# A change to a kernel

A Trainium2 kernel in raw Bass. Each change is traced through the code before it is run; then its result is given, and at the end why.

## The inputs

From the reference program:

~~~python
D_MODEL = 1024
BATCH = 1
SEQ = 256
DEPTH = 2
MLA_HEADS = 8
MLA_NOPE = 64
MLA_ROPE = 32
MLA_V = 64
Q_LORA = 384
KV_LORA = 256
ROPE_BASE = 10000.0
DSA_HEADS = 8
DSA_DIM = 64
IDX_HEADS = 8
IDX_DIM = 32
TOPK_MAX = 256
D_MIX = MLA_HEADS * MLA_V + DSA_HEADS * DSA_DIM
N_EXPERTS = 16
N_GROUPS = 4
EXPERTS_PER_GROUP = N_EXPERTS // N_GROUPS
TOP_K_EXPERTS = 2
GROUP_SCORE_K = 2
D_FF_EXPERT = 512
ALPHA = (2.0 * DEPTH) ** 0.25
BETA = (8.0 * DEPTH) ** -0.25
Q_BLOCK = 128
LN_EPS = 1e-5
RMS_EPS = 1e-6
SPLIT_SIZES = (Q_LORA, KV_LORA, MLA_ROPE, DSA_HEADS * DSA_DIM, DSA_DIM, DSA_DIM,
               IDX_HEADS * IDX_DIM, IDX_DIM, IDX_HEADS)
SPLIT_POINTS = tuple(int(v) for v in np.cumsum(SPLIT_SIZES)[:-1])
IN_COLS = int(sum(SPLIT_SIZES))
DSA_V_START = int(sum(SPLIT_SIZES[:5]))
CTX_LEN = 256
GRID_W = 64
N_EVEN = (DEPTH + 1) // 2
N_ODD = DEPTH // 2
DEEPNORM_ALPHA = (2.0 * DEPTH) ** 0.25
DEEPNORM_BETA = (8.0 * DEPTH) ** -0.25
N_MOD = 9
D_FF = 2816
def setup_inputs(seed=0):
    out = dict(first_inputs(seed))
    for name, value in second_inputs(seed + 1).items():
        if name != "x":
            out[name + "_2"] = value
    return out
def setup_inputs(seed=0):
    import zlib
    import numpy as np
    out = dict(_drawn_inputs(seed))
    spreads = {}
    factors = {'q_norm_g': 8.0,
     'kv_norm_g': 8.0,
     'router_bias': 4.081,
     'ctx_2': 7.544,
     'c_ctx_2': 3.819,
     'ada_b_2': 6.797,
     'gdn_a_log_2': 8.0,
     'gdn_dt_bias_2': 3.738,
     'gdn_out_norm_2': 33.965,
     'cf_dw_bias_2': 8.0,
     'cf_ln_g_2': 34.213,
     'cf_ln_b_2': 32.575,
     'attn_q_norm_2': 24.559,
     'attn_k_norm_2': 29.685}
    for name, (base, spread) in spreads.items():
        noise = np.random.default_rng([zlib.crc32(name.encode()), seed]).standard_normal(out[name].shape)
        drawn = base * np.exp(spread * noise) if base else spread * noise
        out[name] = __import__('jax').numpy.asarray(drawn.astype(out[name].dtype))
    for name, factor in factors.items():
        out[name] = (out[name] * factor).astype(out[name].dtype)
    return out
~~~

## The kernel

This version passes the check below. Parts that the changes do not touch are left out, as marked.

~~~python
from contextlib import ExitStack
import numpy as np
import concourse.bass as bass
from concourse import mybir
F32 = mybir.dt.float32
F32R = mybir.dt.float32r
ALU = mybir.AluOpType
ACT = mybir.ActivationFunctionType
AXX = mybir.AxisListType.X
P = 128
D = 1024
DC = D // P
T = 256
# ... lines 14 to 27 left out
GCONV, CCONV = 5, 31
# ... lines 29 to 64 left out
COLS, NCOLS = columns([(f"{n}{layer}", c) for layer in range(DEPTH) for n, c in PER_LAYER] + [
    ("cond", 2 * DC), ("gconv", 12 * GCONV), ("cconv", CCH * CCONV), ("cbias", CCH), ("clng", CCH), ("clnb", CCH),
    ("qn", 1), ("kn", 1), ("rbias", E_N), ("alog", 2 * GH), ("dtb", 2 * GH), ("outn", GD), ("rw", DC * E_N), ("ln_eps", 1), ("rms_eps", 1)])
CONS, NCONS = columns([
    ("ident", P), ("mean_of", P), ("perm32", P), ("permA", P), ("cos32", T), ("sin32", T), ("cosA", T), ("sinA", T),
    ("causal", TT * T), ("dist", TT * T), ("first4", 4), ("first16", E_N), ("count4", 4), ("rank_base", 4), ("pick", 23), ("tri0", P), ("tri1", P),
    ("lvl0", LEVELS * P), ("lvl1", LEVELS * P), ("fold", 2)])
class Stage:
    def __init__(self, name, base, marks):
        self.name, self.base, self.u0, self.split_units = name, dict(base), None, None
        self.names, self.total, self.seen = {}, {}, {"pe": 0, "act": 0, "dve": 0}
        for eng in ("pe", "act", "dve"):
            m = marks.get(eng, [])
            self.names[eng] = {} if isinstance(m, int) else {n: i + 1 for i, n in enumerate(m)}
            self.total[eng] = (m if isinstance(m, int) else len(m)) + 1
    def unit(self, i):
        return self.u0 + (i if self.split_units is None else self.split_units[i])
    def v(self, eng, name):
        return self.base[eng] + (name if isinstance(name, int) else self.names[eng][name])
    def one(self, eng, name):
        self.seen[eng] += 1
        assert self.names[eng][name] == self.seen[eng], (self.name, eng, name, self.seen[eng])
        return 1
class Chain:
    def __init__(self, eng, step):
        self.eng, self.step, self.n = eng, step, 0
    def __call__(self, ins):
        ins.then_inc(self.step, 1)
        self.n += 1
        self.eng.wait_ge(self.step, self.n)
    def inside(self, i, per_turn):
        c = Chain(self.eng, self.step)
        c.n = self.n + i * per_turn
        return c
def outer(ap, n):
    return ap.unsqueeze(1).broadcast_to([P, n, ap.shape[-1]])
def inner(ap, n):
    return ap.unsqueeze(2).broadcast_to([P, ap.shape[-1], n])
def build(nc, w, out):
    with ExitStack() as ctx:
        def sb(name, shape):
            return ctx.enter_context(nc.sbuf_tensor(name, shape, F32))
        def sem(name):
            return ctx.enter_context(nc.semaphore(name))
        ring = sb("ring", [P, SLOTS, UNIT])
        cols = sb("cols", [P, NCOLS])
        cons = sb("cons", [P, NCONS])
        X = sb("X", [P, DC, N2])
        Y = sb("Y", [P, DC, N2])
        MD = sb("MD", [P, DEPTH, N_MOD, DC, 2])
        condT = sb("condT", [P, DC, 2])
        row = sb("row", [P, 2, N2])
        small = sb("small", [P, 32])
        tmp = sb("tmp", [P, 2, N2])
        def part(memory, name, shape, dt=F32R):
            return memory.enter_context(nc.sbuf_tensor(name, shape, dt))
        with ExitStack() as both_:
            w_hi, w_lo = part(both_, "w_hi", [P, HALVES, D]), part(both_, "w_lo", [P, HALVES, D])
            with ExitStack() as one:
                x_hi, x_lo = part(one, "x_hi", [P, DC, N2]), part(one, "x_lo", [P, DC, N2])
                h_hi, h_lo = part(one, "h_hi", [P, FF_SEGS[0], N2]), part(one, "h_lo", [P, FF_SEGS[0], N2])
            with ExitStack() as other:
                m_hi, m_lo = part(other, "m_hi", [P, DC, T]), part(other, "m_lo", [P, DC, T])
                e_hi, e_lo = part(other, "e_hi", [P, HALVES, T]), part(other, "e_lo", [P, HALVES, T])
                gate_b = part(other, "gate_b", [P, PER_GROUP, T], F32)
        HM = sb("HM", [P, DC, N2])
        AREA = 24000
        area = sb("area", [P, AREA])
# ... lines 133 to 138 stand in the diff
        silu_done, hid_done = sem("silu_done"), sem("hid_done")
        banks_full, banks_read = sem("banks_full"), sem("banks_read")
        xin_done, xhi_done, xlo_done = sem("xin_done"), sem("xhi_done"), sem("xlo_done")
        mod_cond, mod_product, mod_copied = sem("mod_cond"), sem("mod_product"), sem("mod_copied")
        mod_folded, mod_kept, mod_ready = sem("mod_folded"), sem("mod_kept"), sem("mod_ready")
        raw_used, small_silu, small_hid = sem("raw_used"), sem("small_silu"), sem("small_hid")
        back_act, back_dve, slots_in = sem("back_act"), sem("back_dve"), sem("slots_in")
        group_ids = ctx.enter_context(nc.sbuf_tensor("group_ids", [P, GROUPS], mybir.dt.int32))
        def col(name, i=0, n=1):
            a = COLS[name][0] + i
            return cols[:, a:a + n]
        def con(name, a=0, n=None):
            s, c = CONS[name]
            return cons[:, s + a:s + (c if n is None else a + n)]
        ident, mean_of = con("ident"), con("mean_of")
        ones = con("pick", 11, 1).broadcast_to([P, P])
        class Space:
            def __init__(self, at=0, end=AREA, base=area):
                self.at, self.end, self.base = at, end, base
            def take(self, *shape):
                n = int(np.prod(shape))
                v = self.base[:, self.at:self.at + n]
                self.at += n
                assert self.at <= self.end, self.at
                names = "abcd"[:len(shape)]
                if len(shape) > 1:
                    v = v.rearrange(f"p ({' '.join(names)}) -> p {' '.join(names)}", **dict(zip(names, shape)))
                return v
        SQ = Space(4096).take(DC, N2)
        s = Space(11264)
        XG, GS, XT_ = s.take(DC, SLOT_N), s.take(PER_GROUP, SLOT_N), s.take(TT, D)
        S_, ST_, SLOTS_ = s.take(TT, SLOT_N), s.take(len(RANK_SLOTS), T), s.take(SLOT_N)
        HID, R, G, M4 = s.take(HALVES, P), s.take(16, 2 * E_N), s.take(TT, E_N), s.take(16, 16)
        YR = Space(s.at).take(len(RANK_SLOTS), D)
        GB, GBS = s.take(TT * PER_GROUP, P), s.take(TT * PER_GROUP, P)
        s = Space()
        QA, KVA, DQ, IQ, KR = s.take(QC, T), s.take(KVC, T), s.take(4, T), s.take(2, T), s.take(T)
        padded_from = s.at
        IKz, DKz, KRz, KNz = s.take(4, T), s.take(2, T), s.take(4, T), s.take(4, 2, T)
        DVz, Vz = s.take(TT, 2, P), s.take(TT, H, P)
        zero_padded = area[:, padded_from:s.at]
        IW, QN, QR = s.take(TT, H), s.take(4, T), s.take(2, T)
        S1, PT1 = [s.take(2048), s.take(2048)], [s.take(16, P), s.take(16, P)]
        SC, SB, top8 = s.take(TT, 2, T), s.take(H, T), s.take(8)
        OT1 = HM[:, :, 0:T]
        s = Space()
        CI = s.take(12, 2, T + GCONV - 1)
        QKV = s.take(12, N2)
        pair_at = s.at
        GL, VAL = s.take(CCH, 2, T + CCONV - 1), s.take(CCH, N2)
        pair_end = s.at
        SGt = tmp
        Zr, AB, Gg, Bb = s.take(4, 512), s.take(4, 16), s.take(4, 8), s.take(4, 8)
        St, CF = s.take(2, GH * P), s.take(CCH, N2)
        gp = s.take(4, 40)
        small2 = small
        Yf = Y[:].rearrange("p a b -> p (a b)")
        tail_at = s.at
        s = Space()
        rowK, rowV, OR = s.take(4, GH, P), s.take(4, GH, P), s.take(4, GH, P)
        assert s.at <= 12 * 2 * (T + GCONV - 1)
        big = [Y[:].rearrange("p a b -> p (a b)"), HM[:].rearrange("p a b -> p (a b)")]
        half = (pair_end - pair_at) // 2
        def per_direction(d):
            a, b = Space(0, 4096, big[d]), Space(pair_at + d * half, pair_at + (d + 1) * half)
            names = ("gB", "bB", "DEC", "MT", "AT", "XT", "Xi", "R")
            got = {n: a.take(GH, P) for n in names}
            got.update({n: b.take(GH, P) for n in ("Yv", "QS", "ET0", "ET1")})
# ... lines 207 to 222 left out
        def stream(st, tensor, n, first, step, width=UNIT, split=False):
# ... lines 224 to 252 left out
        def moe_stage(name, l):
# ... lines 254 to 256 left out
            for kind, small_, i in MOE_UNITS:
# ... lines 258 to 263 left out
                key = (kind, small_, i)
                done = (raw_used, st.r0 + RAW_AT[key] + 1) if small_ else (lo_done, st.h0 + HALF_AT[key] + 2)
                streams.append((source, UNIT, *done))
            unit_count[0] += len(MOE_UNITS)
            order_at[st.u0] = st
            st.split_units = [MOE_AT[u] for u in MOE_UNITS if u[1] == 0]
            count["h"] += 2 * len(HALF_AT)
            count["c"] += BIG_CHUNKS
            count["b"] += DC
            count["f"] += DC
            count["u"] += len(RAW_AT)
            count["s"] += BIG_CHUNKS * len(RANK_SLOTS)
            count["y"] += len(RANK_SLOTS)
        order_at = {}
        def ffn_stage(name, segments, wu, wd, modulated=None):
            st = stage(name)
            st.segments, st.modulated = segments, modulated
            st.h0, st.c0, st.b0, st.x0, st.k0 = count["h"], count["c"], count["b"], count["x"], count["k"]
            st.f0 = count["f"]
            count["f"] += (DC - 1) * len(segments)
            c, h = 0, st.h0
            for m in segments:
                for tensor, n in ((wu[c:c + m], m), (wd[c // 2:(c + m) // 2], m // 2)):
                    stream(st, tensor, n, h + 2, 2, split=True)
                    h += 2 * n
                c += m
            count.update(h=h, c=st.c0 + c, b=st.b0 + DC * len(segments), x=st.x0 + DC, k=st.k0 + (DC if modulated else 0))
        sites, site_banks, mod_unit_at, sessions = {}, {}, [], []
        def modulation_site(key, n, banks, first_in=None):
            if first_in:
                sessions.append(first_in)
            q0 = len(mod_unit_at)
            sites[key], site_banks[key] = (q0, n, len(sessions)), banks
            for q in range(q0, q0 + n):
                mod_unit_at.append(unit_count[0])
                streams.append((lambda picked, q=q: w["ada"][q // MOD_UNITS][q % MOD_UNITS], UNIT, mod_product, q + 1))
                unit_count[0] += 1
        for l in range(DEPTH):
            n = f"b1.{l}."
            st = stage(n + "in", pe=[f"c{c}" for c in range(14)] + ["rows"], act=[f"c{c}" for c in range(14)] + ["rows"], dve=["zeroed"])
            stream(st, w["w_in"][l], 7, 2, 2)
            stream(st, w["w_in_rows"][l], 1, 15, 1, DC * 72)
            stage(n + "rms", pe=["sums"], act=["sq", "inverse"])
            modulation_site(n + "rms", 2, (4, 5), n + "rms")
            st = stage(n + "up", pe=[f"c{c}" for c in range(10)] + ["rows"], act=[f"c{c}" for c in range(10)] + ["rows"])
            stream(st, w["w_q_up"][l], 2, 3, 3, 3 * QC * P)
            stream(st, w["w_ukv"][l], 1, 11, 1)
            stage(n + "rope", pe=["swapped"])
            modulation_site(n + "rope", 4, (4, 5))
            stage(n + "attend", pe=PE_ORDER1, act=ACT_ORDER1, dve=[x for x in DVE_ORDER1 if x[0] != "s"])
            for u, m in MOD_IN_ATTEND.items():
                modulation_site(f"{n}T{u}", m, (6, 7))
            out_stage(n + "out", w["w_o"][l])
            ln_stage(n + "ln1")
            st = stage(n + "router", pe=["logits", "turn0", "turn1", "counts", "sides", *[f"got{k}" for k in range(DC)], "big", "small"],
                       act=["exp", "turn0", "turn1", "sides", *[f"got{k}" for k in range(DC)], "spread", "big", "small"],
                       dve=["groups", "order", "select", "gates4", "gates"])
            st.x0 = count["x"]
            count["x"] += DC
            moe_stage(n + "moe", l)
            ln_stage(n + "ln2")
        for l in range(DEPTH):
            n = f"b2.{l}."
            ffn_stage(n + "ffn0", FF_SEGS, w["ff_up"][l, 0], w["ff_down"][l, 0], (0, 1))
            ln_stage(n + "ln0")
            if l == 0:
                modulation_site(n + "ln0", 8, (4, 5), n + "ln0")
            stage(n + "mod1")
# ... lines 332 to 338 stand in the diff
                stage(n + "conv", act=["sq", "inverse"], pe=["mean", "var"], dve=["centred", "normed"])
                modulation_site(n + "conv_end", 8, (4, 5), n + "conv")
                stage(n + "l2", pe=["sums"] + [f"spread{c}" for c in range(2 * GH)], act=[f"sq{c}" for c in range(2 * GH)] + ["inverse"],
                      dve=["spread"])
                stage(n + "rows", pe=["k0", "v0", "k1", "v1", "k2", "v2", "k3", "v3"],
                      act=["exp", "k0", "v0", "k1", "v1", "k2", "v2", "k3", "v3"], dve=["dt"])
                for i in range(4):
                    both = lambda *names: [f"{x}.{d}" for x in names for d in range(2)]
                    lv = both("Y0") + [x for j in range(1, LEVELS) for x in both(f"Y{j}", f"Z{j}")]
                    stage(f"{n}scan{i}", pe=both("A", "B") + lv + both("V", "O"),
                          act=both("exp") + both("qs") + both(*[f"Y{j}" for j in range(1, LEVELS)]) + both("vn"),
                          dve=both("inp") + both("dec") + both("mt") + both("at") + both(*[f"X{j}" for j in range(LEVELS)]))
                    modulation_site(f"{n}scan{i}Y", 2, (2, 6))
                stage(n + "merge", pe=["turned"], act=["sq", "inverse"], dve=["sums", "ready"])
                modulation_site(n + "merge", 8, (4, 5))
            else:
                order = [f"q{c}" for c in range(AH)] + [f"k{c}" for c in range(AKV)] + ["v"]
                st = stage(n + "in", pe=order, act=order)
                stream(st, w["attn_in"], 5, 2, 2)
                stream(st, w["attn_v"], 1, 11, 1)
                stage(n + "rms", pe=["sums"] + [f"spread{b}" for b in range(6)], act=[f"sq{b}" for b in range(6)] + ["inverse"],
                      dve=["spread"])
                stage(n + "rope", pe=["swapped"])
                stage(n + "attend", pe=PE_ORDER2, act=ACT_ORDER2, dve=DVE_ORDER2)
            out_stage(n + "out", w["even_out"] if l == 0 else w["attn_out"])
            ln_stage(n + "ln1")
            ffn_stage(n + "ffn1", FF_SEGS, w["ff_up"][l, 1], w["ff_down"][l, 1], (6, 7))
            ln_stage(n + "ln2")
        assert len(mod_unit_at) == DEPTH * MOD_UNITS, len(mod_unit_at)
        def enter(eng, name):
            st = stages[name]
            if st.base["pe"]:
                eng.wait_ge(pe_done, st.base["pe"])
                eng.wait_ge(act_done, st.base["act"])
                eng.wait_ge(dve_done, st.base["dve"])
            return st
        def fl(ap):
            return ap.rearrange("p h k -> p (h k)")
        def fill_ring(sp):
            picked = None
            for u, (source, width, done, value) in enumerate(streams):
                if u in order_at:
                    n = f"b1.{order_at[u].layer}.router"
                    enter(sp, n)
                    sp.dma_start(SLOTS_, w["slots"]).then_inc(slots_in, 16)
                    sp.wait_ge(dve_done, stages[n].v("dve", "order"))
                    picked = [sp.value_load(group_ids[0:1, k:k + 1], min_val=0, max_val=GROUPS - 1) for k in range(GROUPS)]
                if u >= SLOTS:
                    sp.wait_ge(*streams[u - SLOTS][2:])
                sp.dma_start(ring[:, u % SLOTS, 0:width], source(picked)).then_inc(arrived[u % SLOTS], 16)
        def unit_here(pe, u, i=None):
            value = 16 * (u // SLOTS + 1)
            pe.wait_ge(arrived[u % SLOTS], value if i is None else value + 16 * i)
            return ring[:, u % SLOTS, :]
        def dot(pe, dst, pairs):
            for n, (a, b) in enumerate(pairs):
                ins = pe.matmul(dst, a, b, start=(n == 0), stop=(n == len(pairs) - 1))
            return ins
        def three(pe, dst, hi, lo, xh, xl, start, stop):
            pe.matmul(dst, hi, xh, start=start, stop=False, skip_group_check=True)
            pe.matmul(dst, hi, xl, start=False, stop=False, skip_group_check=True)
            return pe.matmul(dst, lo, xh, start=False, stop=stop, skip_group_check=True)
        def split_hi(act, st, j, i):
            u = st.unit(j // 2)
            if j % 2 == 0:
                value = 16 * (u // SLOTS + 1)
                act.wait_ge(arrived[u % SLOTS], value if i is None else value + 16 * i)
            value = st.h0 + j - HALVES + 1
# ... lines 407 to 420 left out
        def ffn_pe(pe, name, n, xh, xl, hh, hl):
# ... lines 422 to 437 left out
            def down(j, f, i, hidden, last):
                hi, lo = half(j, i)
                for at, d in enumerate((4, 5, 6, 7, 0, 1, 2, 3) if hidden else range(DC)):
                    if hidden and d in (0, 2):
                        pe.wait_ge(hid_done, hidden - 1 + d // 2)
                    ins = three(pe, ps[:, d, 0:n], hi[:, d * P:(d + 1) * P], lo[:, d * P:(d + 1) * P],
                                hh[:, f, 0:n], hl[:, f, 0:n], bool(hidden), last)
# ... lines 445 to 479 left out
        def ffn_act(act, name, n, src, xh):
# ... lines 481 to 488 left out
            for m in st.segments:
                def chunk(s_, i):
# ... lines 491 to 495 left out
                    act.activation(row[:, s_ % 2, 0:n], ps[:, 2 * (s_ % 2), 0:n], ACT.Silu).then_inc(silu_done, 1)
# ... lines 497 to 504 left out
        def ffn_dve(dve, link, name, l, n, src, xh, xl, hh, hl, gate):
# ... lines 506 to 513 left out
            for k in range(DC):
                if st.modulated:
                    shift, scale = st.modulated
                    for part_ in range(n // T):
                        c = slice(part_ * T, (part_ + 1) * T)
                        ins = dve.tensor_scalar(Y[:, k, c], X[:, k, c], MD[:, l, scale, k, part_:part_ + 1],
                                                MD[:, l, shift, k, part_:part_ + 1], ALU.mult, ALU.add)
# ... lines 521 to 527 left out
            for seg, m in enumerate(st.segments):
                links = 2
                def chunk(s_, i):
# ... lines 531 to 540 left out
                    chain(dve.tensor_tensor(t, row[:, s_ % 2, 0:n], ps[:, 2 * (s_ % 2) + 1, 0:n], ALU.mult))
                    chain(dve.tensor_copy(hh[:, f, 0:n], t))
                    dve.tensor_tensor(hl[:, f, 0:n], t, hh[:, f, 0:n].bitcast(F32), ALU.subtract).then_inc(hid_done, 1)
# ... lines 544 to 560 left out
                for d in range(DC):
# ... lines 562 to 565 left out
                    for part_ in range(n // T):
                        cc = slice(part_ * T, (part_ + 1) * T)
                        ins = dve.scalar_tensor_tensor(Y[:, d, cc], ps[:, d, cc], MD[:, l, gate, d, part_:part_ + 1],
# ... lines 569 to 609 left out
        def ln_act(act, link, name, n, g, b, follows=None):
# ... lines 611 to 616 left out
            power(act, link, row[:, 0, 0:n], row[:, 1, 0:n], ps[:, 1, 0:n], 1.0, col("ln_eps")).then_inc(act_done, st.one("act", "inverse"))
            for k in range(DC):
                act.wait_ge(dve_done, st.v("dve", f"scaled{k}"))
                act.activation(X[:, k, 0:n], Y[:, k, 0:n], ACT.Identity, scale=col(g, k), bias=col(b, k))
            act.drain().then_inc(act_done, 1)
        def ln_dve(dve, link, name, n, follows=None):
# ... lines 623 to 630 left out
            for k in range(DC):
                dve.tensor_tensor(Y[:, k, 0:n], Y[:, k, 0:n], row[:, 0, 0:n], ALU.mult)\
# ... lines 633 to 791 left out
        def rms1_act(act, link, n):
# ... lines 793 to 796 left out
            act.activation(row[:, 1, 0:T], ps[:, 0, 0:T], ACT.Ln, scale=float(D) / Q_LORA, bias=col("rms_eps"))
            link(act.activation(row[:, 1, T:N2], ps[:, 1, 0:T], ACT.Ln, scale=float(D) / KV_LORA, bias=col("rms_eps")))
            act.activation(row[:, 0, :], row[:, 1, :], ACT.Exp, scale=-0.5).then_inc(act_done, st.one("act", "inverse"))
            act.drain().then_inc(act_done, 1)
        def rms1_dve(dve, link, n, l):
            st = enter(dve, n)
            dve.wait_ge(act_done, st.v("act", "inverse"))
            for k in range(QC):
                dve.scalar_tensor_tensor(QA[:, k, :], QA[:, k, :], col(f"qg{l}", k), row[:, 0, 0:T], ALU.mult, ALU.mult)
            for k in range(KVC):
                dve.scalar_tensor_tensor(KVA[:, k, :], KVA[:, k, :], col(f"kvg{l}", k), row[:, 0, T:N2], ALU.mult, ALU.mult)
# ... lines 808 to 951 left out
        def router_dve(dve, link, n, l):
# ... lines 953 to 963 left out
            link(dve.tensor_tensor(te(2), te(1), outer(col("rbias", 0, E_N), TT), ALU.add))
# ... lines 965 to 989 left out
            key, place, pick_, base = [M4[:, 0, 4 * i:4 * i + 4] for i in range(4)]
            dve.wait_ge(pe_done, st.v("pe", "counts"))
            link(dve.scalar_tensor_tensor(key, ps[:, 6, 0:4], 4.0, con("first4"), ALU.mult, ALU.add))
            link(dve.tensor_tensor(sq(1), outer(key, 4), inner(key, 4), ALU.is_gt))
# ... lines 994 to 1094 left out
        def moe_act(act, n):
# ... lines 1096 to 1099 left out
            for h in range(2 * len(units_)):
                kind, _, c = units_[h // 2]
                if kind == "U" and h % 2 == 0:
# ... lines 1103 to 1105 left out
                    act.activation(row[:, c % 2, 0:T], ps[:, 2 * (c % 2), 0:T], ACT.Silu).then_inc(silu_done, 1)
# ... lines 1107 to 1112 left out
            for i in range(BIG_CHUNKS * len(RANK_SLOTS)):
# ... lines 1114 to 1119 left out
                act.activation(row[:, i % 2, 0:RANK_SLOTS[r]], ps[:, i % 2, 0:RANK_SLOTS[r]], ACT.Silu).then_inc(small_silu, 1)
# ... lines 1121 to 1124 left out
        def moe_dve(dve, link, n):
# ... lines 1126 to 1130 left out
            for h in range(2 * len(units_)):
                kind, _, c = units_[h // 2]
                if kind == "U" and h % 2 == 1:
# ... lines 1134 to 1136 left out
                    link(dve.tensor_tensor(t, row[:, c % 2, 0:T], ps[:, 2 * (c % 2) + 1, 0:T], ALU.mult))
# ... lines 1138 to 1144 left out
            def rows_out(r):
                dve.wait_ge(raw_used, st.r0 + RAW_AT["D", 1, (r + 1) * BIG_CHUNKS // 2 - 1] + 1)
                m = RANK_SLOTS[r]
                dve.tensor_copy(YR[0:m, r, 512:D], ps[0:m, 3, :]).then_inc(back_dve, 1)
            for i in range(BIG_CHUNKS * len(RANK_SLOTS)):
                r = i // BIG_CHUNKS
                a, m = RANK_AT[r], RANK_SLOTS[r]
                dve.wait_ge(small_silu, st.s0 + i + 1)
                t = tmp[:, i % 2, 0:m]
                link(dve.tensor_tensor(t, row[:, i % 2, 0:m], ps[:, i % 2, T:T + m], ALU.mult))
                if i >= HALVES:
                    dve.wait_ge(raw_used, st.r0 + RAW_AT["D", 1, (i - HALVES) // 2] + 1)
                dve.tensor_tensor(HID[:, i % HALVES, 0:m], t, GS[:, i % BIG_CHUNKS // 4, a:a + m], ALU.mult).then_inc(small_hid, 1)
                if r and i % BIG_CHUNKS == 1:
                    rows_out(r - 1)
            rows_out(len(RANK_SLOTS) - 1)
            for d in range(DC):
                dve.wait_ge(banks_full, st.f0 + d // 2 * 2 + 2)
                dve.tensor_tensor(Y[:, d, 0:T], acc(d), Y[:, d, 0:T], ALU.add).then_inc(banks_read, 1)
            dve.drain().then_inc(dve_done, 1)
        cond32 = tmp[:, 0, 0:DC * 32].rearrange("p (k e) -> p k e", k=DC)
        sums = [tmp[:, 0, 256:512], tmp[:, 1, 0:256]]
        def modulation(pe, key, banks):
            q0, n, session = sites[key]
            pe.wait_ge(mod_cond, session)
            if q0:
                pe.wait_ge(mod_kept, list(sites).index(key))
            def product(q):
                wt = unit_here(pe, mod_unit_at[q])
                if q - q0 >= 2:
                    pe.wait_ge(mod_copied, q - 1)
                for r in range(2):
                    for j in range(4):
                        k = 4 * r + j
                        ins = pe.matmul(ps[32 * j:32 * j + 32, banks[(q - q0) % 2], 0:256], cond32[:, k, :], wt[:, k * 256:(k + 1) * 256],
                                        start=r == 0, stop=r == 1, tile_position=(0, 32 * j), skip_group_check=True)
                ins.then_inc(mod_product, 1)
            def folded(q):
                pe.wait_ge(mod_copied, q + 1)
                for c in range(2):
                    at = 256 + 4 * ((q - q0) // 2) + 2 * c
                    ins = pe.matmul(ps[:, banks[(q - q0) % 2], at:at + 2], sums[q % 2][:, c * P:(c + 1) * P], con("fold"),
                                    start=True, stop=True, skip_group_check=True)
                ins.then_inc(mod_folded, 1)
            for q in range(q0, q0 + n):
                product(q)
                if q > q0:
                    folded(q - 1)
            folded(q0 + n - 1)
        def modulation_kept(pe, key):
            pe.wait_ge(mod_kept, list(sites).index(key) + 1)
        def modulation_copies(eng, copy, key):
            q0, n, session = sites[key]
            banks = site_banks[key]
            for q in range(q0, q0 + n):
                eng.wait_ge(mod_product, q + 1)
                if q >= 2:
                    eng.wait_ge(mod_folded, q - 1)
                copy(sums[q % 2], ps[:, banks[(q - q0) % 2], 0:256]).then_inc(mod_copied, 1)
            eng.wait_ge(mod_folded, q0 + n)
            l, u0 = q0 // MOD_UNITS, q0 % MOD_UNITS
            raw = MD[:, l, :, :, :].rearrange("p m k b -> p (m k b)")[:, 4 * u0:4 * (u0 + n)].rearrange("p (i e) -> p i e", e=8)
            for e in range(2):
                ins = copy(raw[:, :, 4 * e:4 * e + 4], ps[:, banks[e], 256:256 + 2 * n].rearrange("p (i e) -> p i e", e=4))
            ins.then_inc(mod_kept, 1)
        def act_copies(act, key):
            modulation_copies(act, lambda out_, in_: act.activation(out_, in_, ACT.Copy), key)
        def modulation_pool(pool):
# ... lines 1213 to 1218 stand in the diff
                    pool.tensor_copy(cond32.rearrange("p k (a b) -> p k a b", b=2), condT[:].unsqueeze(2).broadcast_to([P, DC, 16, 2]))                        .then_inc(mod_cond, 1)
                pool.wait_ge(mod_kept, at + 1)
                l, u0 = q0 // MOD_UNITS, q0 % MOD_UNITS
                a = COLS[f"adab{l}"][0] + 2 * u0
                raw = MD[:, l, :, :, :].rearrange("p m k b -> p (m k) b")[:, 2 * u0:2 * (u0 + n), :]
                pool.tensor_tensor(raw, raw, inner(cols[:, a:a + 2 * n], 2), ALU.add)
                if (q0 + n) % MOD_UNITS == 0:
                    pool.drain()
                    for m in (1, 4, 7):
                        pool.tensor_scalar(MD[:, l, m, :, :], MD[:, l, m, :, :], 1.0, None, ALU.add)
                    for m in (2, 8):
                        pool.tensor_scalar(MD[:, l, m, :, :], MD[:, l, m, :, :], 0.5, None, ALU.mult)
                    pool.drain().then_inc(mod_ready, 1)
        def in2_pe(pe, n):
            st = enter(pe, n)
            for c in range(20):
                wt = unit_here(pe, st.u0 + c // 2)
                if c >= 8:
                    pe.wait_ge(act_done, st.v("act", f"c{c - 8}"))
                o = (c % 2) * D
                dot(pe, ps[:, c % 8, :], [(wt[:, o + k * P:o + (k + 1) * P], HM[:, k, :]) for k in range(DC)])\
                    .then_inc(pe_done, st.one("pe", f"c{c}"))
            wt = unit_here(pe, st.u0 + 10)
            pe.wait_ge(act_done, st.v("act", "c15"))
            for t in range(4):
                ins = dot(pe, ps[:, 4, t * 16:t * 16 + 16], [(HM[:, k, tile(t)], wt[:, k * 16:k * 16 + 16]) for k in range(DC)])
            ins.then_inc(pe_done, st.one("pe", "ab"))
            pe.wait_ge(act_done, st.v("act", "c19"))
            for u in range(2):
                wt = unit_here(pe, st.u0 + 11 + u)
                for t in range(4):
                    for k in range(4):
                        ins = pe.matmul(ps[:, t, :], HM[:, 4 * u + k, tile(t)], wt[:, k * 512:(k + 1) * 512],
                                        start=(u == 0 and k == 0), stop=(u == 1 and k == 3))
            ins.then_inc(pe_done, st.one("pe", "z"))
            pe.drain().then_inc(pe_done, 1)
        def seqs(ap):
            return ap.rearrange("p (s t) -> p s t", s=2)
        def in2_act(act, n):
            st = enter(act, n)
            for i in range(CCH):
                c = 2 * i
                copy_marked(act, st, c, [(VAL[:, i, :], ps[:, c, :])], f"c{c}")
                act.wait_ge(pe_done, st.v("pe", f"c{c + 1}"))
                if i > 1:
                    act.wait_ge(dve_done, st.v("dve", f"g{i - 2}"))
                act.activation(SGt[:, i % 2, :], ps[:, c + 1, :], ACT.Sigmoid).then_inc(act_done, st.one("act", f"c{c + 1}"))
            for c in range(12):
# ... lines 1267 to 1282 stand in the diff
                dve.wait_ge(act_done, st.v("act", f"c{1 + 2 * i}"))
                dve.tensor_tensor(GL[:, i, :, hl:hl + T], seqs(VAL[:, i, :]), seqs(SGt[:, i % 2, :]), ALU.mult)\
                   .then_inc(dve_done, st.one("dve", f"g{i}"))
            glu(0)
            for c in range(CCH):
                if c < CCH - 1:
                    glu(c + 1)
                dve.wait_ge(dve_done, st.v("dve", f"g{c}"))
                o = seqs(CF[:, c, :])
# ... lines 1292 to 1307 stand in the diff
            dve.scalar_tensor_tensor(CF, outer(ps[:, 0, :], CCH), -float(D) / (CCH * P), CF, ALU.mult, ALU.add)\
               .then_inc(dve_done, st.one("dve", "centred"))
            dve.wait_ge(act_done, st.v("act", "inverse"))
            dve.tensor_tensor(CF, CF, outer(row[:, 0, :], CCH), ALU.mult).then_inc(dve_done, st.one("dve", "normed"))
            dve.drain().then_inc(dve_done, 1)
        def conv_act(act, link, n):
            st = enter(act, n)
            act.wait_ge(dve_done, st.v("dve", "centred"))
            act.activation(Y[:, 0:CCH, :], CF, ACT.Square).then_inc(act_done, st.one("act", "sq"))
            act.wait_ge(pe_done, st.v("pe", "var"))
            power(act, link, row[:, 0, :], row[:, 1, :], ps[:, 1, :], float(D) / (CCH * P), col("ln_eps"))\
                .then_inc(act_done, st.one("act", "inverse"))
            act.wait_ge(dve_done, st.v("dve", "normed"))
            for c in range(CCH):
                act.activation(CF[:, c, :], CF[:, c, :], ACT.Silu, bias=col("clnb", c), scale=col("clng", c))
            act.drain().then_inc(act_done, 1)
        def conv_pe(pe, n):
            st = enter(pe, n)
            dot(pe, ps[:, 0, :], [(mean_of, CF[:, c, :]) for c in range(CCH)]).then_inc(pe_done, st.one("pe", "mean"))
            pe.wait_ge(act_done, st.v("act", "sq"))
            dot(pe, ps[:, 1, :], [(mean_of, Y[:, c, :]) for c in range(CCH)]).then_inc(pe_done, st.one("pe", "var"))
            pe.drain().then_inc(pe_done, 1)
            modulation(pe, n + "_end", site_banks[n + "_end"])
        def pick(c, n):
            return con("pick", 11 - c, n)
        spread_c = Y[:, 0:3, :].rearrange("p a b -> p (a b)").rearrange("p (c q) -> p c q", q=P)
        def l2_pe(pe, n):
            st = enter(pe, n)
            modulation_kept(pe, n[:-2] + "conv_end")
            for c in range(2 * GH):
                pe.wait_ge(act_done, st.v("act", f"sq{c}"))
                ins = pe.matmul(ps[0:2 * GH, 0, :], pick(c, 2 * GH), HM[:, c, :], start=(c == 0), stop=(c == 2 * GH - 1))
            ins.then_inc(pe_done, st.one("pe", "sums"))
            pe.wait_ge(dve_done, st.v("dve", "spread"))
            pe.wait_ge(act_done, st.v("act", "inverse"))
            for c in range(2 * GH):
                pe.matmul(ps[:, c, :], spread_c[0:2 * GH, c, :], row[0:2 * GH, 0, :], start=True, stop=True)\
                    .then_inc(pe_done, st.one("pe", f"spread{c}"))
            pe.drain().then_inc(pe_done, 1)
        def l2_act(act, link, n):
            st = enter(act, n)
            for c in range(2 * GH):
                act.activation(HM[:, c, :], QKV[:, c, :], ACT.Square).then_inc(act_done, st.one("act", f"sq{c}"))
            act.wait_ge(pe_done, st.v("pe", "sums"))
            power(act, link, row[0:2 * GH, 0, :], row[0:2 * GH, 1, :], ps[0:2 * GH, 0, :], 1.0, col("rms_eps")[0:2 * GH])\
                .then_inc(act_done, st.one("act", "inverse"))
            act.drain().then_inc(act_done, 1)
        def l2_dve(dve, link, n):
            st = enter(dve, n)
            dve.tensor_copy(spread_c, inner(con("ident", 0, 12), P)).then_inc(dve_done, st.one("dve", "spread"))
            for c in range(2 * GH):
                dve.wait_ge(pe_done, st.v("pe", f"spread{c}"))
                if c < GH:
                    dve.scalar_tensor_tensor(QKV[:, c, :], QKV[:, c, :], GD ** -0.5, ps[:, c, :], ALU.mult, ALU.mult)
                else:
                    dve.tensor_tensor(QKV[:, c, :], QKV[:, c, :], ps[:, c, :], ALU.mult)
            dve.drain().then_inc(dve_done, 1)
        def rows_pe(pe, n):
            st = enter(pe, n)
            for t in range(4):
                for i, kind in enumerate("kv"):
                    b = 2 * t + i
                    for h in range(GH):
                        ins = pe.transpose(ps[:, b, h * P:(h + 1) * P], QKV[:, GH * (1 + i) + h, tile(t)], ident)
                    ins.then_inc(pe_done, st.one("pe", f"{kind}{t}"))
            pe.drain().then_inc(pe_done, 1)
        def rows_act(act, link, n):
            st = enter(act, n)
            act.activation(gp[:, 0, 32:40], col("alog", 0, 8), ACT.Exp)
# ... lines 1377 to 1386 left out
        def rows_dve(dve, link, n):
            st = enter(dve, n)
            x, neg, e, m = [gp[:, :, 8 * i:8 * i + 8] for i in range(4)]
            link(dve.tensor_tensor(x, AB[:, :, 0:8], outer(col("dtb", 0, 8), 4), ALU.add))
# ... lines 1391 to 1566 left out
        def merge_act(act, link, n):
# ... lines 1568 to 1571 left out
            power(act, link, small2[:, 0:16], small2[:, 16:32], small2[:, 0:16], 1.0 / GD, col("rms_eps"))\
# ... lines 1573 to 1577 left out
        def merge_dve(dve, link, n):
# ... lines 1579 to 1585 left out
            link(dve.tensor_tensor(o3, o3, outer(col("outn", 0, P), 16), ALU.mult))
# ... lines 1587 to 1626 left out
        def rms3_pe(pe, n):
# ... lines 1628 to 1635 left out
            for c in range(HEADS3):
                ins = pe.matmul(ps[:, c // 2, (c % 2) * T:(c % 2 + 1) * T], spread_c[0:HEADS3, c, :], row[0:HEADS3, 0, 0:T],
# ... lines 1638 to 1641 left out
        def rms3_act(act, link, n):
# ... lines 1643 to 1647 left out
            power(act, link, row[0:HEADS3, 0, 0:T], row[0:HEADS3, 1, 0:T], ps[0:HEADS3, 0, 0:T], 1.0 / AD, col("rms_eps")[0:HEADS3])\
                .then_inc(act_done, st.one("act", "inverse"))
            act.drain().then_inc(act_done, 1)
        def rms3_dve(dve, link, n):
            st = enter(dve, n)
            dve.tensor_copy(spread_c, inner(con("ident", 0, 12), P)).then_inc(dve_done, st.one("dve", "spread"))
            for b in range(6):
                dve.wait_ge(pe_done, st.v("pe", f"spread{b}"))
                dve.scalar_tensor_tensor(heads3[:, 2 * b:2 * b + 2, :], heads3[:, 2 * b:2 * b + 2, :], col("qn" if 2 * b < AH else "kn"),
# ... lines 1657 to 1690 left out
        def _(act):
            link = Chain(act, act_step)
# ... lines 1693 to 1696 left out
            link(act.activation(condT[:].rearrange("p a b -> p (a b)"), col("cond", 0, 2 * DC), ACT.Silu))
            for l in range(DEPTH):
# ... lines 1699 to 1710 left out
                ln_act(act, link, n + "ln2", T, f"ln2g{l}", f"ln2b{l}", "b2.0.ffn0" if l == DEPTH - 1 else None)
            for l in range(DEPTH):
                n = f"b2.{l}."
# ... lines 1714 to 1718 left out
                if l == 0:
                    in2_act(act, n + "in")
                    conv_act(act, link, n + "conv")
# ... lines 1722 to 1735 left out
                ln_act(act, link, n + "ln2", m, f"lng2{l}", f"lnb2{l}", f"b2.{l + 1}.ffn0" if l < DEPTH - 1 else None)
        @block.vector
        def _(dve):
            link = Chain(dve, dve_step)
            dve.wait_ge(tables_in, 32)
            for l in range(DEPTH):
# ... lines 1742 to 1752 left out
                ln_dve(dve, link, n + "ln2", T, "b2.0.ffn0" if l == DEPTH - 1 else None)
            dve.wait_ge(ctx_in, 16)
            for l in range(DEPTH):
                n = f"b2.{l}."
# ... lines 1757 to 1760 left out
                if l == 0:
                    in2_dve(dve, link, n + "in")
                    conv_dve(dve, link, n + "conv")
                    modulation_copies(dve, dve.tensor_copy, n + "conv_end")
# ... lines 1765 to 1778 left out
                ln_dve(dve, link, n + "ln2", m, f"b2.{l + 1}.ffn0" if l < DEPTH - 1 else None)
# ... lines 1780 to 1783 left out
        def _(pe):
# ... lines 1785 to 1799 left out
            for l in range(DEPTH):
                n = f"b2.{l}."
# ... lines 1802 to 1806 left out
                if l == 0:
                    modulation_kept(pe, n + "ln0")
                    in2_pe(pe, n + "in")
                    conv_pe(pe, n + "conv")
# ... lines 1811 to 1871 left out
def lay_out(a):
# ... lines 1873 to 1916 left out
    c["gconv"] = a["even_qkv_conv_2"][0].T.reshape(12, P, GCONV).transpose(1, 0, 2).reshape(P, -1)
    c["cconv"] = a["cf_dw_conv_2"][0].T.reshape(CCH, P, CCONV).transpose(1, 0, 2).reshape(P, -1)
# ... lines 1919 to 1942 left out
~~~

## The check

Each version is built for the chip and then run in the instruction-level simulator with its race detector on. The run must end, and the outputs must be finite and agree with the reference within bounds. A version can fail by a data race, a semaphore race, a deadlock, NaN or inf, wrong values, a read of memory that it has not written, or a refusal by the build. The simulator fills memory that was never written with NaN and refuses most reads of bytes that still belong to an earlier tile. The race detector takes semaphore waits and drains, with what follows from them, as order. Queue order serves between TensorE's matmuls and transposes, except in the row-tile case below; on another engine it does not order a compute instruction's write after an earlier compute instruction's read, whatever the distance. It also counts as data races, when nothing orders them, two engines on one PSUM bank and 32-partition quadrant, reads included; two matmuls from different row tiles of one tiling mode into one bank and quadrant; and two Pool instructions in which different Q7 cores both read or both write the same 16 partitions, the cores being counted from each operand's start partition. A wait on an engine's compute instruction covers its earlier compute instructions. Most reads of SBUF or PSUM bytes last written under another tensor's name are refused, padding included.

## Change 1, to the kernel above

~~~diff
--- before.py
+++ after.py
@@ -133,6 +133,7 @@
         ps = ctx.enter_context(nc.psum_tensor("ps", [P, 8, 512], F32))
         pe_done, act_done, dve_done = sem("pe_done"), sem("act_done"), sem("dve_done")
         act_step, dve_step = sem("act_step"), sem("dve_step")
+        pool_step, pool_conv = sem("pool_step"), sem("pool_conv")
         arrived = [sem(f"arrived{i}") for i in range(SLOTS)]
         x_in, ctx_in, tables_in, out_done = sem("x_in"), sem("ctx_in"), sem("tables_in"), sem("out_done")
         hi_done, lo_done, half_used = sem("hi_done"), sem("lo_done"), sem("half_used")
@@ -332,7 +333,7 @@
             if l == 0:
                 order = [f"c{c}" for c in range(20)]
                 st = stage(n + "in", pe=order + ["ab", "z"], act=order + ["ab"] + [f"silu{c}" for c in range(12)] + ["z"],
-                           dve=["g0", "g1", "g2", "g3"] + [f"conv{c}" for c in range(12)])
+                           dve=["g0", "g1", "g2", "g3"])
                 stream(st, w["even_in"], 10, 2, 2)
                 stream(st, w["even_ab"], 1, 21, 1, DC * 16)
                 stream(st, w["even_z"], 2, 22, 0)
@@ -1213,6 +1214,8 @@
             started = 0
             pool.wait_ge(act_step, 1)
             for at, (key, (q0, n, session)) in enumerate(sites.items()):
+                if key == "b2.0.conv_end":
+                    in2_pool(pool, "b2.0.in")
                 if session > started:
                     started = session
                     enter(pool, sessions[session - 1])
@@ -1267,16 +1270,14 @@
                 copy_marked(act, st, c % 8, [(CI[:, c, :, 2:2 + T], seqs(ps[:, c % 8, :]))], f"c{c + 8}")
             copy_marked(act, st, 4, [(AB.rearrange("p a b -> p (a b)"), ps[:, 4, 0:64])], "ab")
             for c in range(12):
-                act.wait_ge(dve_done, st.v("dve", f"conv{c}"))
+                act.wait_ge(pool_conv, c + 1)
                 act.activation(QKV[:, c, :], QKV[:, c, :], ACT.Silu).then_inc(act_done, st.one("act", f"silu{c}"))
             act.wait_ge(pe_done, st.v("pe", "z"))
             act.activation(Zr, ps[:, 0:4, :], ACT.Silu).then_inc(act_done, st.one("act", "z"))
             act.drain().then_inc(act_done, 1)
         def in2_dve(dve, link, n):
             st = enter(dve, n)
-            hc, hl = GCONV // 2, CCONV // 2
-            dve.memset(CI[:, :, :, 0:hc].rearrange("p a b c -> p (a b) c"), 0.0)
-            dve.memset(CI[:, :, :, hc + T:].rearrange("p a b c -> p (a b) c"), 0.0)
+            hl = CCONV // 2
             dve.memset(GL[:, :, :, 0:hl].rearrange("p a b c -> p (a b) c"), 0.0)
             dve.memset(GL[:, :, :, hl + T:].rearrange("p a b c -> p (a b) c"), 0.0)
             def glu(i):
@@ -1292,16 +1293,22 @@
                 link(dve.tensor_scalar(o, GL[:, c, :, 0:T], col("cconv", c * CCONV), col("cbias", c), ALU.mult, ALU.add))
                 for k in range(1, CCONV):
                     link(dve.scalar_tensor_tensor(o, GL[:, c, :, k:k + T], col("cconv", c * CCONV + k), o, ALU.mult, ALU.add))
+            dve.drain().then_inc(dve_done, 1)
+        def in2_pool(pool, n):
+            st = enter(pool, n)
+            pool_link = Chain(pool, pool_step)
+            hc = GCONV // 2
+            pool.memset(CI[:, :, :, 0:hc].rearrange("p a b c -> p (a b) c"), 0.0)
+            pool_link(pool.memset(CI[:, :, :, hc + T:].rearrange("p a b c -> p (a b) c"), 0.0))
             for c in range(12):
                 o = seqs(QKV[:, c, :])
-                dve.wait_ge(act_done, st.v("act", f"c{c + 8}"))
-                link(dve.tensor_scalar(o, CI[:, c, :, 0:T], col("gconv", c * GCONV), None, ALU.mult))
+                pool.wait_ge(act_done, st.v("act", f"c{c + 8}"))
+                pool_link(pool.tensor_scalar(o, CI[:, c, :, 0:T], col("gconv", c * GCONV), None, ALU.mult))
                 for k in range(1, GCONV):
-                    ins = dve.scalar_tensor_tensor(o, CI[:, c, :, k:k + T], col("gconv", c * GCONV + k), o, ALU.mult, ALU.add)
+                    ins = pool.scalar_tensor_tensor(o, CI[:, c, :, k:k + T], col("gconv", c * GCONV + k), o, ALU.mult, ALU.add)
                     if k < GCONV - 1:
-                        link(ins)
-                ins.then_inc(dve_done, st.one("dve", f"conv{c}"))
-            dve.drain().then_inc(dve_done, 1)
+                        pool_link(ins)
+                ins.then_inc(pool_conv, 1)
         def conv_dve(dve, link, n):
             st = enter(dve, n)
             dve.wait_ge(pe_done, st.v("pe", "mean"))
~~~

### Trace

1. Hunks in order.
- Hunk 1 adds two semaphores, `pool_step` and `pool_conv`.
- Hunk 2 cuts the dve mark list of stage `b2.0.in` to `g0..g3`, so its dve total goes from 17 to 5.
- Hunk 3 calls `in2_pool(pool, "b2.0.in")` inside the site loop of `modulation_pool`, ahead of key `b2.0.conv_end`.
- Hunk 4 makes the QKV Silu on ACT wait on `pool_conv, c + 1`, no longer on `dve_done`.
- Hunk 4 also drops the two CI edge memsets from `in2_dve`.
- Hunk 5 moves the 12-chunk, 5-tap convolution from DVE to Pool. It touches CI, QKV, `gconv` and a new `Chain` on `pool_step`. The DVE drain stays at the end of `in2_dve`.

2. Counts of the dve marks. `self.total[eng] = len(m) + 1` gives 5. The printed `in2_dve` increments `dve_done` once per `glu(i)` through `st.one("dve", f"g{i}")` for i = 0..3, and once at `dve.drain().then_inc(dve_done, 1)`. That is 5. `one` asserts order: names map g0..g3 to 1..4, and glu is called 0, then 1, 2, 3. The bases of all later stages shift together by 12. Printed waits use `st.v`, so no literal goes stale. `dve_step` is used through `link` alone, whose `n` falls with the removed calls.

3. Position of the call on Pool. `sites` is a dict in insertion order: the b1 sites, `b2.0.ln0`, `b2.0.conv_end`, the scan sites, then merge. When the loop reaches `conv_end`, the ln0 iteration has passed `pool.wait_ge(mod_kept, at + 1)` and any scaling of MD with `mod_ready`. Does Pool block something that PE or ACT needs before stage `in`? PE does `modulation_kept(pe, n + "ln0")` before `in2_pe`, and that count comes from copies made on PE products, not from Pool work still to come. Every site after ln0 on Pool belongs to the session of `conv_end`, which enters `b2.0.conv`, a later stage. Nothing is held back.

4. Is there a cycle between ACT and Pool? ACT does chunks c0..c7, then copies c8..c19 into CI with marks c8..c19, then "ab", then waits for `pool_conv` 1. Pool waits for `act_done` at `c{c+8}`: c = 0 needs c8, c = 6 needs c14, c = 11 needs c19. All of these precede ACT's first `pool_conv` wait. PE needs ACT's c15 and c19 marks for "ab" and "z", which precede it too. DVE's g marks gate ACT only for `i > 1` (g0, g1), and DVE needs only c1, c3, c5, c7 from ACT. The wait graph is acyclic.

5. Semaphore values. Each c has one `tensor_scalar` and taps k = 1..4. Taps 1..3 go through `pool_link`; tap 4 carries `then_inc(pool_conv, 1)`. For `pool_step`: second memset 1; c = 0 gives 2, 3, 4, 5; c = 6 gives 26..29; c = 11 gives 46..49. `Chain` waits after each one. `pool_conv` reaches 12 by one engine in order, and ACT's last wait is 12. Each instruction carries at most a single increment, and only Pool raises either semaphore.

6. Does Pool read its own writes in order? The first memset has no increment, but the chained second one is waited on, and a wait on an engine's compute instruction covers its earlier compute instructions, so both CI edges are settled before c = 0 reads columns 0..255. Tap k reads `o` after the wait on tap k−1. Tap 4 of chunk c is unwaited on Pool, while the next `tensor_scalar` writes chunk c+1 of QKV and reads chunk c+1 of CI, so bytes are disjoint. The Trainium skill's GPSIMD page warns that consecutive Pool instructions are no barrier between Q7 cores; here every operand starts at partition 0, so each core touches only its own 16 partitions.

7. Race of the edge memsets with ACT's copies? CI's last dimension is 256 + 4 = 260. Pool clears 0:2 and 258:260; ACT writes `2:2 + T`, that is 2..257. Disjoint bytes. Both engines `enter` the stage, so older contents of `area` are finished with. The body columns are ordered by `act_done`, which Pool awaits per chunk.

8. QKV: Pool's last tap raises `pool_conv` to c+1; ACT waits c+1, then reads and rewrites chunk c. Pool never returns to chunk c. Is a later reuse of CI or QKV covered, now that `dve_done` no longer speaks for the convolution? `enter` waits on pe, act and dve only. Act's base for `conv` includes the drain after silu11, which followed `pool_conv >= 12`, which covers all earlier Pool reads of CI. That chain carries Pool's work into every later stage, `rowK` over CI included.

9. Reads of tables. `col("gconv", ...)` lies in `cols`. Pool starts with `pool.wait_ge(act_step, 1)`, which follows ACT's Silu on `col("cond", ...)`. ACT's own table wait sits in left-out lines; Pool's bias add already reads `cols` under that order, and `enter` now adds the stage bases.

10. After `in2_pool`, the loop enters `b2.0.conv` and writes `cond32` in `tmp`. SGt is `tmp`, read by DVE in glu. DVE's base for `conv` includes its drain, so those reads are over. DVE's shorter `in` stage ends earlier, but `enter` still awaits ACT's and PE's totals, and `conv_dve` touches CF and `ps` only past that.

11. Legality. All Pool operands are SBUF: CI, QKV, cols; no PSUM. Shapes are [128, 2, 256] for `o` and the CI slice, [128, 1] for the scalar, and [128, 24, 2] for the memsets, with dim 0 stepping one row. `tensor_scalar` on Pool stands in `modulation_pool` with immediates; here it takes a pointer scalar. Is `scalar_tensor_tensor` accepted on Pool? The Trainium skill does not say; it names `tensor_tensor`, `iota`, `memset`, `tensor_copy` there. That point stays open as the remaining build risk. Two further semaphores are small against the 256 on the core, of which some are reserved.

12. Sharing of the SBUF port pair by Pool and DVE taps costs time, since one blocks, but moves no value. The arithmetic is the same fp32 sequence of taps.

13. Weighing. No certain fault turns up in order, counts or bytes. The riskiest new access is Pool's unwaited last tap into QKV against ACT's Silu, closed by `act.wait_ge(pool_conv, c + 1)`. The likely alternative is a refusal of `pool.scalar_tensor_tensor`, which nothing printed establishes. The forecast is that the version should pass.

Verdict before the run: it passes the check (chance of passing: 70 in 100).

### Result

The version was refused by the build.

~~~text
ValueError: I-10771: Engine Pool is invalid for TensorScalarPtr instruction. Must be DVE. A scalar_tensor_tensor runs only on the Vector engine (DVE), and the compiler refuses the program. Use nc.vector.scalar_tensor_tensor
  line 1787, in build: @block.gpsimd
  line 1789, in _: modulation_pool(pool)
  line 1218, in modulation_pool: in2_pool(pool, "b2.0.in")
  line 1308, in in2_pool: ins = pool.scalar_tensor_tensor(o, CI[:, c, :, k:k + T], col("gconv", c * GCONV + k), o, ALU.mult, ALU.add)
~~~

## Trying a fix

Step 11 left open, and step 13 named, the fault that I-10771 reports at line 1308: hunk 5 issues each tap through `pool.scalar_tensor_tensor`, which runs only on DVE. A repair needs Pool's multiply and add apart, with scratch; `Y[:, CCH, :]` is idle here and the scan stages overwrite it.

~~~diff
--- before.py
+++ after.py
@@ -1299,4 +1299,5 @@
             pool_link = Chain(pool, pool_step)
             hc = GCONV // 2
+            t = seqs(Y[:, CCH, :])
             pool.memset(CI[:, :, :, 0:hc].rearrange("p a b c -> p (a b) c"), 0.0)
             pool_link(pool.memset(CI[:, :, :, hc + T:].rearrange("p a b c -> p (a b) c"), 0.0))
@@ -1306,5 +1307,6 @@
                 pool_link(pool.tensor_scalar(o, CI[:, c, :, 0:T], col("gconv", c * GCONV), None, ALU.mult))
                 for k in range(1, GCONV):
-                    ins = pool.scalar_tensor_tensor(o, CI[:, c, :, k:k + T], col("gconv", c * GCONV + k), o, ALU.mult, ALU.add)
+                    pool_link(pool.tensor_scalar(t, CI[:, c, :, k:k + T], col("gconv", c * GCONV + k), None, ALU.mult))
+                    ins = pool.tensor_tensor(o, o, t, ALU.add)
                     if k < GCONV - 1:
                         pool_link(ins)
~~~

The build reached line 1308 past a pointer-scalar `tensor_scalar` on Pool, and `tensor_tensor` already runs there. `pool_step` now ends at 1 + 12 * 8 = 97. Each add waits for its product. The next chunk's first chained wait covers the unwaited last add before `t` is rewritten. `enter` and `pool_conv` bound the use of `Y`. A later refusal of the pointer scalar, or an access in left-out lines, remains the risk; a pass is likely. Chance of passing: 85 in 100.

The patched version passed the check.

The run confirms the split tap, the pointer scalar on Pool, the scratch in `Y` and the order around them; it was not run on a chip. The patch cures the fault and keeps the convolution on Pool. It gives up the fused tap: each of the 48 taps now takes two Pool instructions and one more chained wait. That the scan stages overwrite `Y[:, CCH, :]` rests partly on left-out lines; the printed ones only place their buffers there.

## Why change 1 failed

The rule comes from the message: a `scalar_tensor_tensor` runs only on the Vector engine. The two memsets and the `pool.tensor_scalar` with a pointer scalar that precede the call in `in2_pool` were not refused. In the kernel before the change the same tap was `dve.scalar_tensor_tensor`, so the choice of engine itself protected it.

The trace in hindsight. Step 11 met the deciding place and left it open: "Is `scalar_tensor_tensor` accepted on Pool?" Step 13 then called refusal "the likely alternative" yet forecast a pass.

Printed code offered a warning, though no proof: every printed `scalar_tensor_tensor` before the change is a `dve` call, while the printed Pool arithmetic in `modulation_pool` uses only `tensor_tensor`, `tensor_scalar` and `tensor_copy`. An instruction with no printed Pool precedent deserved more weight.

The count in step 5 holds for the refused version: one memset plus twelve times four links is 49. That version was never simulated. The patched version was, with the same call place, the same `enter` and the same `pool_conv` waits that steps 3, 4, 7 and 8 argue for, and the check found no fault in them.

To carry over. When compute is moved from the Vector engine to Pool, check each instruction's legality on Pool before its ordering; by this message `scalar_tensor_tensor` is Vector only, and a separate `tensor_scalar` and `tensor_tensor` were accepted.
